# A change to a kernel

A Trainium2 kernel in Tile for eight cores. Each change is traced through the code before it is run; then its result is given, and at the end why.

## The inputs

From the reference program:

~~~python
D_MODEL = 2048
BATCH = 1
SEQ = 256
DEPTH = 2
HEAD_DIM = 128
A_HEADS = 6
A_HALF = HEAD_DIM // 2
A_WIDTH = A_HEADS * HEAD_DIM
B_HEADS = 6
B_WIDTH = B_HEADS * HEAD_DIM
B_Q_RANK = 512
B_KV_RANK = 256
IDX_HEADS = 16
IDX_DIM = 64
TOPK_MAX = 256
C_GROUPS = 4
C_GROUP_DIM = 128
C_WIDTH = C_GROUPS * C_GROUP_DIM
CHUNK = 128
MIX_WIDTH = A_WIDTH + B_WIDTH + C_WIDTH
IN_SIZES = (A_WIDTH, A_WIDTH, A_WIDTH, B_Q_RANK, B_KV_RANK, IDX_DIM, IDX_HEADS, C_WIDTH, C_WIDTH)
IN_COLS = sum(IN_SIZES)
MEM_LEN = 256
X_HEADS = 4
X_DIM = 128
FFN_HIDDEN = ((-(-8 * D_MODEL // 3) + 255) // 256) * 256
REL_BUCKETS = 32
REL_MAX_DIST = 128
REL_HEADS = A_HEADS + B_HEADS
Q_BLOCK = 128
EPS = 1e-6
kernel_name = "hybrid_diffattn_dsa_gmlp_block"
_drawn_inputs = setup_float32
def setup_float32(seed: int = 0) -> dict:
    key = jax.random.key(0)
    ks = iter(jax.random.split(key, 40))
    f32 = jnp.float32
    def nrm(shape, scale):
        return jax.random.normal(next(ks), shape, f32) * scale
    def gain(shape):
        return 1.0 + 0.05 * jax.random.normal(next(ks), shape, f32)
    L = DEPTH
    return {
        "x": nrm((BATCH, SEQ, D_MODEL), 1.0),
        "mem": nrm((BATCH, MEM_LEN, D_MODEL), 1.0),
        "rel_bias": nrm((REL_BUCKETS, REL_HEADS), 0.5),
        "mix_pre_g": gain((L, D_MODEL)),
        "mix_post_g": gain((L, D_MODEL)),
        "w_in": nrm((L, D_MODEL, IN_COLS), D_MODEL ** -0.5),
        "w_out": nrm((L, MIX_WIDTH, D_MODEL), MIX_WIDTH ** -0.5),
        "a_lambda": nrm((L, 4, A_HALF), 0.1),
        "a_sub_g": gain((L, HEAD_DIM)),
        "b_cq_g": gain((L, B_Q_RANK)),
        "b_ckv_g": gain((L, B_KV_RANK)),
        "b_w_uq": nrm((L, B_Q_RANK, B_HEADS, HEAD_DIM), B_Q_RANK ** -0.5),
        "b_w_qidx": nrm((L, B_Q_RANK, IDX_HEADS, IDX_DIM), B_Q_RANK ** -0.5),
        "b_w_uk": nrm((L, B_KV_RANK, B_HEADS, HEAD_DIM), B_KV_RANK ** -0.5),
        "b_w_uv": nrm((L, B_KV_RANK, B_HEADS, HEAD_DIM), B_KV_RANK ** -0.5),
        "c_ln_g": gain((L, C_WIDTH)),
        "c_ln_b": nrm((L, C_WIDTH), 0.02),
        "c_w_s": nrm((L, C_GROUPS, CHUNK, CHUNK), CHUNK ** -0.5),
        "c_b_s": 1.0 + nrm((L, C_GROUPS, CHUNK), 0.1),
        "x_pre_g": gain((L, D_MODEL)),
        "x_post_g": gain((L, D_MODEL)),
        "mem_g": gain((L, D_MODEL)),
        "x_wq": nrm((L, D_MODEL, X_HEADS, X_DIM), D_MODEL ** -0.5),
        "x_wkv": nrm((L, D_MODEL, 2, X_HEADS, X_DIM), D_MODEL ** -0.5),
        "x_wo": nrm((L, X_HEADS, X_DIM, D_MODEL), (X_HEADS * X_DIM) ** -0.5),
        "f_pre_g": gain((L, D_MODEL)),
        "f_post_g": gain((L, D_MODEL)),
        "f_w_gu": nrm((L, D_MODEL, 2, FFN_HIDDEN), D_MODEL ** -0.5),
        "f_w_down": nrm((L, FFN_HIDDEN, D_MODEL), FFN_HIDDEN ** -0.5),
    }
def setup_float32(seed=0):
    import zlib
    import numpy as np
    out = dict(_drawn_inputs(seed))
    spreads = {}
    factors = {'c_ln_g': 2.936, 'c_ln_b': 6.375, 'b_ckv_g': 3.322}
    for name, (base, spread) in spreads.items():
        noise = np.random.default_rng([zlib.crc32(name.encode()), seed]).standard_normal(out[name].shape)
        drawn = base * np.exp(spread * noise) if base else spread * noise
        out[name] = __import__('jax').numpy.asarray(drawn.astype(out[name].dtype))
    for name, factor in factors.items():
        out[name] = (out[name] * factor).astype(out[name].dtype)
    return out
def setup_inputs():
    return {k: jnp.asarray(v).astype(jnp.bfloat16) for k, v in setup_float32(0).items()}
~~~

## The kernel

This version passes the check below. Parts that the changes do not touch are left out, as marked.

~~~python
import math
import numpy as np
import concourse.bass as bass
from concourse import mybir
F32 = mybir.dt.float32
F16 = mybir.dt.float16
I32 = mybir.dt.int32
BF = mybir.dt.bfloat16
ALU = mybir.AluOpType
ACTF = mybir.ActivationFunctionType
AX = mybir.AxisListType
GROUPS = [list(range(8))]
NEG = -1.0e30
EPS = 1e-6
GC1 = 0.044715
GC0 = math.sqrt(2.0 / math.pi)
def input_shard_spec():
    ax = ("core_a", "core_b", "hbm")
    return {
        "x": (None, ax, None),
        "mem": (None, ax, None),
        "w_out": (None, None, ax),
        "f_w_gu": (None, None, None, ax),
        "f_w_down": (None, ax, None),
        "x_wkv": (None, None, "core_a", ("core_b", "hbm"), None),
    }
def _bucket_table():
    u = np.arange(512)
    dist = 255 - u
    n = np.maximum(dist, 0)
    nf = np.maximum(n, 1).astype(np.float32)
    large = 16 + (np.log(nf / np.float32(16)) / np.float32(math.log(8.0)) * np.float32(16)).astype(np.int32)
    b = np.where(n < 16, n, np.minimum(large, 31))
    oh = np.zeros((32, 512), np.float32)
    oh[b, u] = 1.0
    neg = np.zeros((12, 512), np.float32)
    neg[:, dist < 0] = NEG
    return oh, neg
def kernel(tc, ins, outs):
# ... lines 40 to 42 left out
    V, A, GP = nc.vector, nc.scalar, nc.gpsimd
# ... lines 44 to 67 left out
    LB = 32 * 513 + 512
    LA = 128 * 513 + 512
    tabB = nc.dram_tensor("tabB", [6, LB], BF)
    tabA = nc.dram_tensor("tabA", [1, LA], BF)
    import contextlib
    with contextlib.ExitStack() as es:
# ... lines 74 to 78 left out
        s1 = es.enter_context(tc.sbuf_pool(name="s1", bufs=1))
        pp = es.enter_context(tc.psum_pool(name="pp", bufs=8))
        def ps(dt=F32):
            return pp.tile([128, 512 if dt == F32 else 1024], dt, tag="ps", name="ps", bufs=7)
        def pl_():
            return pp.tile([128, 512], F32, tag="pl", name="pl", bufs=1)
        def mm(o, l, r, start, stop):
            nc.tensor.matmul(o, l, r, start=start, stop=stop)
        def chain(o, terms):
            n = len(terms)
            for i, (l, r) in enumerate(terms):
                mm(o, l, r, i == 0, i == n - 1)
        def PR(P2):
            return ((0, 0), (0, 1), (1, 0)) if P2 == 2 else ((0, 0),)
        xown = s1.tile([32, 2048], BF, tag="nrec", name="xown")
        sync.dma_start(out=xown[:], in_=ins["x"][0])
        identf = cst.tile([128, 128], F32, name="identf")
        sync.dma_start(out=identf[:], in_=d_id[:, :])
        g0 = s1.tile([32, 128], BF, tag="g0", name="g0")
        sync.dma_start(out=g0[:], in_=ins["mix_pre_g"][:, :].rearrange("l (r p) -> (l r) p", p=128))
        identb = cst.tile([128, 128], BF, name="identb")
        V.tensor_copy(identb[:], identf[:])
        identh = cst.tile([128, 128], F16, name="identh")
        GP.tensor_copy(identh[:], identf[:])
        def ones_tile(val, name, dt=F32):
            t = cst.tile([128, 128], dt, name=name)
            GP.memset(t[:], val)
            return t
# ... lines 107 to 109 left out
        onesr = cst.tile([1, 128], F32, name="onesr")
        GP.memset(onesr[:], 1.0)
        epsr = cst.tile([1, 32], F32, name="epsr")
        GP.memset(epsr[:], EPS)
        junk = cst.tile([1, 32], F32, name="junk")
        A.square(junk[:], epsr[:])
        def warm(rhs, n):
            p = ps()
            for _ in range(n):
                mm(p[:, 0:256], identb[:], rhs, True, True)
        G = cst.tile([128, 256], F32, name="G")
        GO = dict(mix_pre=(0, 16), mix_post=(32, 16), x_pre=(64, 16), x_post=(96, 16), cq=(128, 4), ckv=(136, 2), lng=(140, 4), lnb=(148, 4), sub=(156, 1),
                  f_pre=(160, 16), f_post=(192, 16), mem=(224, 16))
        def gcol(l, name):
            o, K = GO[name]
            return G[:, o + l * K:o + (l + 1) * K]
        def bg(l, name):
            return gcol(l, name).unsqueeze(2).broadcast_to([128, GO[name][1], 32])
        def load_win(l):
            w = w2.tile([128, 16, 618], BF, name=f"win{l}", offset=0)
# ... lines 130 to 132 left out
            def ld(c0, n, off, ks=(0, 8)):
                for k0 in ks:
                    sync.dma_start(out=w[:, k0:k0 + 8, c0:c0 + n],
                                   in_=wi[k0 * 128:(k0 + 8) * 128, bass.ds(off, n)].rearrange("(k p) c -> p k c", p=128))
            def first(i):
                if i == 0:
                    ld(256, 128, toff)
                else:
                    ld(512, 64, pid * 64 + 3664)
                    ld(576, 42, pid * 42 + 2816)
            def rest(i, after, ks=(0, 8)):
                c0, off = ((0, h * 128), (128, h * 128 + 768), (384, h * 128 + 1536))[i]
                if after is not None:
                    for k0 in ks:
                        gate(w[0:1, k0, c0:c0 + 1], after)
                ld(c0, 128, off, ks)
            return w, first, rest
        def load_b1(l, after):
            qx = w2.tile([128, 4, 1024], BF, name=f"qx{l}", offset=25920)
            if after is not None:
                gate(qx[0:1, 0, 0:1], after)
            sync.dma_start(out=qx[:], in_=ins["b_w_qidx"][l].rearrange("(k p) g d -> p k (g d)", p=128))
            return qx
        def load_uk(l, after):
            uk = w2.tile([128, 2, 768], BF, name=f"uk{l}", offset=34112)
            if after is not None:
                gate(uk[0:1, 0, 0:1], after)
            sync.dma_start(out=uk[:], in_=ins["b_w_uk"][l].rearrange("(k p) h d -> p k (h d)", p=128))
            return uk, w2.tile([128, 6, 256], BF, name=f"ukT{l}", offset=40256)
        def load_uq(l, after):
            uq = w2.tile([128, 4, 768], BF, name=f"uq{l}", offset=19776)
            if after is not None:
                gate(uq[0:1, 0, 0:1], after)
            sync.dma_start(out=uq[:], in_=ins["b_w_uq"][l].rearrange("(k p) h d -> p k (h d)", p=128))
            return uq
        def load_uv(l, after):
            uv = w2.tile([128, 2, 768], BF, name=f"uv{l}", offset=37184)
            if after is not None:
                gate(uv[0:1, 0, 0:1], after)
            sync.dma_start(out=uv[:], in_=ins["b_w_uv"][l].rearrange("(k p) h d -> p k (h d)", p=128))
            return uv
        def make_ukT(uk, ukT):
            for q, pt in enumerate((ps(BF), ps(BF))):
                for hh in range(3):
                    for rb in range(2):
                        nc.tensor.transpose(pt[:, (hh * 2 + rb) * 128:(hh * 2 + rb + 1) * 128], uk[:, rb, (q * 3 + hh) * 128:(q * 3 + hh + 1) * 128], identb[:])
                yield lambda q=q, pt=pt: A.copy(ukT[:, q * 3:q * 3 + 3, :].rearrange("p h r -> p (h r)"), pt[:, 0:768])
        def load_out(l, after):
            w = wp.tile([128, 16, 256], BF, tag="wout", name="wout")
            if after is not None:
                gate(w[0:1, 0, 0:1], after)
            sync.dma_start(out=w[:], in_=ins["w_out"][l].rearrange("(k p) c -> p k c", p=128))
            return w
        def load_wkv(l, after):
            w = wp.tile([128, 16, 128], BF, tag="wkv", name="wkv")
            if after is not None:
                gate(w[0:1, 0, 0:1], after)
            sync.dma_start(out=w[:], in_=ins["x_wkv"][l].rearrange("(k p) a b e -> p k (a b e)", p=128))
            return w
        def load_x(l, g0, g1, g2):
            wq = big.tile([128, 16, 512], BF, tag="xg", name="wq")
            wo = big.tile([128, 4, 2048], BF, tag="wo", name="wo")
# ... lines 195 to 206 left out
        def gate(dst, src):
            GP.tensor_copy(dst, src)
        def load_f(l, after):
            gu = []
            for q in range(4):
                g = w2.tile([128, 4, 1408], BF, name=f"gu{l}_{q}", offset=q * 11264)
                gate(g[0:1, 0, 0:1], after)
                sync.dma_start(out=g[:], in_=ins["f_w_gu"][l, q * 512:(q + 1) * 512].rearrange("(k p) c f -> p k (c f)", p=128))
                gu.append(g)
            return gu
        def load_d(l, after):
            d0 = big.tile([128, 4, 2048], BF, tag="wo", name="dn0")
            gate(d0[0:1, 0, 0:1], after)
            gate(d0[0:1, 2, 0:1], after)
            for k0 in (0, 2):
                sync.dma_start(out=d0[:, k0:k0 + 2, :], in_=ins["f_w_down"][l, k0 * 128:k0 * 128 + 256, :].rearrange("(k p) d -> p k d", p=128))
            d1 = big.tile([128, 2, 2048], BF, tag="mBg", name="dn1")
            gate(d1[0:1, 0, 0:1], after)
            gate(d1[0:1, 1, 0:1], after)
            sync.dma_start(out=d1[:, 0, :], in_=ins["f_w_down"][l, 512:640, :])
            sync.dma_start(out=d1[0:64, 1, :], in_=ins["f_w_down"][l, 640:704, :])
            return d0, d1
        class Block:
            def __init__(self, dsts):
                self.cm = tc.collective(replica_groups=GROUPS, shared_outs=[d for d in dsts], sems=len(dsts))
                self.cc = self.cm.__enter__()
                self.left = list(self.cc.sems)
            def _do(self, dst, src, **kw):
                r = self.left.pop(0)
                inc = self.cc.remote_dma_broadcast_einops(dst, src, remote_sem=r, **kw)
                self.cc.wait_inc(r, inc, acquire=[dst])
            def gather(self, dst, src):
                self._do(dst, src, repeat="R p f -> S p R f")
            def a2a(self, dst, src):
                self._do(dst, src, rearrange="R p S f -> S p R f")
            def close(self):
                assert not self.left
                self.cm.__exit__(None, None, None)
        def rpow_ops(out_, x, V=V):
            n = x.shape[-1]
            y = st.tile([128, 32], F32, tag="nwt_y", name="nwt_y", bufs=4)[:, 0:n]
            a = st.tile([128, 32], F32, tag="nwt_a", name="nwt_a", bufs=4)[:, 0:n]
            b = st.tile([128, 32], F32, tag="nwt_b", name="nwt_b", bufs=4)[:, 0:n]
            K, S1, S2, S3 = -0.8854068918443446, 2.962670158893355, 3.4810908023523335, 2.45271783684787
            ops = [lambda: V.tensor_scalar(out=y.bitcast(I32), in0=x.bitcast(I32), scalar1=-0.5, scalar2=float(0x5F1FFFF9), op0=ALU.mult, op1=ALU.add)]
            if V is GP:
                ops += [lambda: GP.tensor_tensor(out=a, in0=y, in1=y, op=ALU.mult),
                        lambda: GP.tensor_tensor(out=a, in0=a, in1=x, op=ALU.mult),
                        lambda: GP.tensor_scalar(out=b, in0=a, scalar1=K, scalar2=S1, op0=ALU.mult, op1=ALU.add),
                        lambda: GP.tensor_tensor(out=b, in0=b, in1=a, op=ALU.mult),
                        lambda: GP.tensor_scalar(out=b, in0=b, scalar1=K, scalar2=S2, op0=ALU.mult, op1=ALU.add),
                        lambda: GP.tensor_tensor(out=b, in0=b, in1=a, op=ALU.mult),
                        lambda: GP.tensor_scalar(out=b, in0=b, scalar1=K, scalar2=S3, op0=ALU.mult, op1=ALU.add),
                        lambda: GP.tensor_tensor(out=out_, in0=b, in1=y, op=ALU.mult)]
            else:
                ops += [lambda: V.scalar_tensor_tensor(out=a, in0=y, scalar=K, in1=y, op0=ALU.mult, op1=ALU.mult),
                        lambda: V.tensor_tensor(out=a, in0=a, in1=x, op=ALU.mult),
                        lambda: V.scalar_tensor_tensor(out=b, in0=a, scalar=S1, in1=a, op0=ALU.add, op1=ALU.mult),
                        lambda: V.scalar_tensor_tensor(out=b, in0=b, scalar=S2, in1=a, op0=ALU.add, op1=ALU.mult),
                        lambda: V.scalar_tensor_tensor(out=out_, in0=b, scalar=S3, in1=y, op0=ALU.add, op1=ALU.mult)]
            return ops
        def rpow(out_, x):
            for f in rpow_ops(out_, x):
                f()
        def rms_sum(src3, ones):
            K = src3.shape[1]
            p = ps()
            mm(p[:, 0:32], onesr[:], epsr[:], True, False)
            sq = s1.tile([128, 16, 32], F32, tag="sq", name="sq")
            red = st.tile([128, 2, 32], F32, tag="red", name="red")
            nh = 2 if K == 16 else 1
            for i in range(nh):
                a, b = i * K // nh, (i + 1) * K // nh
                A.square(sq[:, a:b, :], src3[:, a:b, :])
                V.tensor_reduce(out=red[:, i, :], in_=sq[:, a:b, :].rearrange("p k t -> p t k"), axis=AX.X, op=ALU.add)
                mm(p[:, 0:32], ones[:], red[:, i, :], False, i == nh - 1)
            return p
        def rms_scale(src3, ones):
            p = rms_sum(src3, ones)
            r = st.tile([128, 32], F32, tag="rsc", name="rsc", bufs=3)
            rpow(r[:], p[:, 0:32])
            return r
        def bt(r, K):
            return r[:].unsqueeze(1).broadcast_to([128, K, 32])
        def norm_split(src3, l, gname, s16, P2, E=None):
            for ops in norm_phases(src3, l, gname, s16, P2, E):
                for f in ops:
                    f()
        def norm_phases(src3, l, gname, s16, P2, E=None, E2=None, RP=None):
            u = s1.tile([128, 16, 32], F32, tag="u", name="u")
            (E or GP).tensor_tensor(out=u[:], in0=src3, in1=bg(l, gname), op=ALU.mult)
            p = rms_sum(src3, ones2048)
            r = st.tile([128, 32], F32, tag="rsc", name="rsc", bufs=3)
            if RP is None:
                yield rpow_ops(r[:], p[:, 0:32])
            else:
                yield
                ms_ = st.tile([128, 32], F32, tag="rms", name="ms_", bufs=1)
                A.copy(ms_[:], p[:, 0:32])
                yield rpow_ops(r[:], ms_[:], RP)
            E2 = E2 or V
            E2.tensor_tensor(out=s16[:, 0], in0=u[:], in1=bt(r, 16), op=ALU.mult)
            if P2 == 2:
                w = s1.tile([128, 16, 32], F32, tag="dx", name="u2")
                (GP if E2 is GP else E or GP).tensor_tensor(out=w[:], in0=u[:], in1=bt(r, 16), op=ALU.mult)
                E2.tensor_sub(s16[:, 1], w[:], s16[:, 0])
        class Residual:
            def __init__(self, l, gname, E=None):
                self.l, self.gname, self.E = l, gname, E or GP
                self.u = s1.tile([128, 16, 32], F32, tag="u", name="u")
                self.sq = s1.tile([128, 16, 32], F32, tag="sq", name="sq")
                self.red = st.tile([128, 2, 32], F32, tag="red", name="red")
            def half(self, i, d):
                g = gcol(self.l, self.gname)[:, 8 * i:8 * i + 8].unsqueeze(2).broadcast_to([128, 8, 32])
                self.E.tensor_tensor(out=self.u[:, 8 * i:8 * i + 8], in0=d, in1=g, op=ALU.mult)
                A.square(self.sq[:, 8 * i:8 * i + 8], d)
                V.tensor_reduce(out=self.red[:, i, :], in_=self.sq[:, 8 * i:8 * i + 8].rearrange("p k t -> p t k"), axis=AX.X, op=ALU.add)
            def finish(self, h):
                self.p = ps()
                mm(self.p[:, 0:32], onesr[:], epsr[:], True, False)
                for i in range(2):
                    mm(self.p[:, 0:32], ones2048[:], self.red[:, i, :], False, i == 1)
                r = st.tile([128, 32], F32, tag="rsc", name="rsc", bufs=3)
                rpow(r[:], self.p[:, 0:32])
                for i in (0, 8):
                    V.tensor_tensor(out=self.u[:, i:i + 8], in0=self.u[:, i:i + 8], in1=bt(r, 8), op=ALU.mult)
                    V.tensor_add(h[:, i:i + 8], h[:, i:i + 8], self.u[:, i:i + 8])
        def split_ps(dst, p, P2, scale=None):
            if scale is None:
                A.copy(dst(0), p)
                if P2 == 2:
                    V.tensor_sub(dst(1), p, dst(0))
            else:
                A.mul(dst(0), p, scale)
                if P2 == 2:
                    V.scalar_tensor_tensor(out=dst(1), in0=p, scalar=scale, in1=dst(0), op0=ALU.mult, op1=ALU.subtract)
        def softmax(p_ps, rows, n, e):
            m = st.tile([128, 2], F32, tag="sm_m", name="sm_m")
            V.tensor_reduce(out=m[0:rows, 0:1], in_=p_ps, axis=AX.X, op=ALU.max, negate=True)
            A.activation(e, p_ps, ACTF.Exp, bias=m[0:rows, 0:1], accum_out=m[0:rows, 1:2])
            r = st.tile([128, 1], F32, tag="sm_r", name="sm_r")
            V.reciprocal(r[0:rows, :], m[0:rows, 1:2])
            return r
        def ident_for(dt):
            return identf if dt == F32 else identh
        h = cst.tile([128, 16, 32], F32, name="h")
        memT = cst.tile([128, 16, 32], F32, name="memT")
        def to_T(src, dst):
            pt = ps(BF)
            for k in range(16):
                nc.tensor.transpose(pt[:, k * 32:(k + 1) * 32], src[:, k * 128:(k + 1) * 128], identb[0:32, 0:32])
            V.tensor_copy(dst[:], pt[:, 0:512].rearrange("p (k t) -> p k t", k=16))
        to_T(xown, h)
        pt = ps(BF)
        nc.tensor.transpose(pt[:, 0:32], g0[:], identb[0:32, 0:32])
        V.tensor_copy(G[:, 0:32], pt[:, 0:32])
        W = {}
        W["win"], win_first, W["win_rest"] = load_win(0)
        win_first(0)
        g_pid = GP.partition_id()
        gA = s1.tile([128, 128], BF, tag="gA", name="gA")
        gB = s1.tile([128, 128], BF, tag="gB", name="gB")
        full = dict(mix_post="mix_post_g", x_pre="x_pre_g", x_post="x_post_g", cq="b_cq_g", ckv="b_ckv_g", lng="c_ln_g", lnb="c_ln_b", sub="a_sub_g",
                    f_pre="f_pre_g", f_post="f_post_g", mem="mem_g")
        for tl, base, names in ((gB, 160, ("mem", "f_pre", "f_post")), (gA, 32, ("mix_post", "x_pre", "x_post", "cq", "ckv", "lng", "lnb", "sub"))):
            for n in names:
                o, K = GO[n]
                sync.dma_start(out=tl[o - base:o - base + 2 * K, :], in_=ins[full[n]][:, :].rearrange("l (r p) -> (l r) p", p=128))
        memown = s1.tile([32, 2048], BF, tag="vh", name="memown")
        sync.dma_start(out=memown[:], in_=ins["mem"][0])
        rb_b = s1.tile([32, 16], BF, name="rb_b")
        GP.dma_start(out=rb_b[:, 0:12], in_=ins["rel_bias"][:, :])
        GP.dma_start(out=rb_b[:, 12:13], in_=ins["rel_bias"][:, bass.ds(g_pid % 6, 1)])
        ohf = s1.tile([32, 512], F32, tag="cvc", name="ohf")
        GP.dma_start(out=ohf[:], in_=d_tab[:, 0:512])
        negt = s1.tile([32, 512], F32, tag="osend", name="negt")
        GP.dma_start(out=negt[:], in_=d_tab[:, 512:1024])
        cc32 = cst.tile([128, 304], F32, name="cc32")
        GP.dma_start(out=cc32[:], in_=d_cc[bass.ds(g_pid, 1), :, :].rearrange("o p f -> (o p) f"))
        cd32 = s1.tile([32, 640], F32, tag="mh", name="cd32")
        GP.dma_start(out=cd32[:], in_=d_cd[bass.ds(g_pid, 1), :, :].rearrange("o p f -> (o p) f"))
        lamt = s1.tile([128, 8, 64], BF, tag="at", name="lamt")
        GP.dma_start(out=lamt[:], in_=ins["a_lambda"][:, :, :].rearrange("l a d -> (l a d)").partition_broadcast(128))
        trow = (g_pid & 3) * 32
        ws = s1.tile([32, 8, 128], BF, tag="ck", name="ws")
        GP.dma_start(out=ws[:], in_=ins["c_w_s"][:, :, bass.ds(trow, 32), :].rearrange("l g t s -> t (l g) s"))
        bs = s1.tile([128, 8, 32], BF, tag="bs", name="bs")
        def small_prep():
            for tl, base, n in ((gB, 160, 96), (gA, 32, 126)):
                pt = ps(BF)
                nc.tensor.transpose(pt[:, 0:n], tl[0:n, :], identb[0:n, 0:n])
                V.tensor_copy(G[:, base:base + n], pt[:, 0:n])
            to_T(memown, memT)
            CT["e4"] = cc32[:, 0:256].rearrange("p (a b) -> p a b", a=2)
            CT["sel"] = cc32[:, 256:288]
            CT["hm"] = cc32[:, 288:304]
            cb = cst.tile([32, 640], BF, name="cb")
            A.copy(cb[:], cd32[:])
            CT["caus"] = cb[:, 0:256]
            CT["chm"] = cb[:, 256:512]
            CT["rep"] = cb[:, 512:640]
        def bias_tables():
            ohb = s1.tile([32, 512], BF, tag="acc", name="ohb")
            GP.tensor_copy(ohb[:], ohf[:])
            pt = ps()
            mm(pt[0:6, :], rb_b[:, 6:12], ohb[:], True, True)
            tB = s1.tile([6, 512], BF, tag="work", name="tB")
            V.tensor_add(tB[:], pt[0:6, :], negt[0:6, :])
            pt = ps()
            mm(pt[0:1, :], rb_b[:, 12:13], ohb[:], True, True)
            tA = s1.tile([1, 512], BF, tag="kidT", name="tA")
            V.tensor_add(tA[:], pt[0:1, :], negt[0:1, :])
            return tA, tB
        def bias_load(tA, tB):
            sync.dma_start(out=tabB[:, 0:32 * 513].rearrange("h (i u) -> h i u", u=513)[:, :, 0:512],
                           in_=tB[:].unsqueeze(1).broadcast_to([6, 32, 512]))
            sync.dma_start(out=tabA[:, 0:128 * 513].rearrange("h (i u) -> h i u", u=513)[:, :, 0:512],
                           in_=tA[:].unsqueeze(1).broadcast_to([1, 128, 512]))
        def bias_read():
            biasB = cst.tile([128, 2, 256], BF, name="biasB")
            boff = 255 - pid * 32
            for hh in range(6):
                sync.dma_start(out=biasB[(hh % 4) * 32:(hh % 4) * 32 + 32, hh // 4, :],
                               in_=tabB[hh, bass.ds(boff, 32 * 512)].rearrange("(i u) -> i u", u=512)[:, 0:256])
            biasA = cst.tile([128, 2, 256], BF, name="biasA")
            for t in range(2):
                o = 255 - 128 * t
                sync.dma_start(out=biasA[:, t, :], in_=tabA[0, o:o + 128 * 512].rearrange("(i u) -> i u", u=512)[:, 0:256])
            return biasA, biasB
        def prep_scalars():
            res = []
            wm2 = s1.tile([32, 2, 4, 2, 128], BF, tag="vh", name="wm2")
            lp = s1.tile([128, 4, 64], F32, tag="lp", name="lp")
            V.tensor_tensor(out=lp[:], in0=lamt[:, 0:8:2, :], in1=lamt[:, 1:8:2, :], op=ALU.mult)
            ls = s1.tile([128, 4], F32, tag="ls", name="ls")
            V.tensor_reduce(out=ls[:], in_=lp[:], axis=AX.X, op=ALU.add)
            le = s1.tile([128, 4], F32, tag="le", name="le")
            A.activation(le[:], ls[:], ACTF.Exp)
            for l in range(2):
                lam_init = 0.8 - 0.6 * math.exp(-0.3 * l)
                nlam = cst.tile([128, 1], F32, name=f"nlam{l}")
                V.scalar_tensor_tensor(out=nlam[:], in0=le[:, 2 * l + 1:2 * l + 2], scalar=-lam_init, in1=le[:, 2 * l:2 * l + 1], op0=ALU.add, op1=ALU.subtract)
                subg = cst.tile([128, 1], F32, name=f"subg{l}")
                V.tensor_scalar(out=subg[:], in0=gcol(l, "sub"), scalar1=1.0 - lam_init, scalar2=None, op0=ALU.mult)
                wm = wm2[:, l]
                for hf in range(2):
                    V.tensor_tensor(out=wm[:, :, hf, :], in0=ws[:, 4 * l:4 * l + 4], in1=CT["chm"][:, hf * 128:(hf + 1) * 128].unsqueeze(1).broadcast_to([32, 4, 128]), op=ALU.mult)
                res.append((nlam, subg, wm))
            return res
        def prep_spatial(pre):
            wmTs = []
            pt = ps(BF)
            for l in range(2):
                nlam, subg, wm = pre[l]
                for g in range(4):
                    for hf in range(2):
                        o = l * 256 + (hf * 4 + g) * 32
                        nc.tensor.transpose(pt[:, o:o + 32], wm[:, g, hf, :], identb[0:32, 0:32])
            for l in range(2):
                wmT = cst.tile([128, 2, 4, 32], BF, name=f"wmT{l}")
                A.copy(wmT[:].rearrange("p a g t -> p (a g t)"), pt[:, l * 256:(l + 1) * 256])
                wmTs.append(wmT)
            yield
            pt = ps()
            for l in range(2):
                wmT = wmTs[l]
                for hf in range(2):
                    mm(pt[:, l * 128:(l + 1) * 128], ones1[:], wmT[:, hf].rearrange("p g t -> p (g t)"), hf == 0, hf == 1)
            for l in range(2):
                nlam, subg, wm = pre[l]
                wmT = wmTs[l]
                Z = cst.tile([128, 4, 32], F32, name=f"Z{l}")
                V.tensor_tensor(out=Z[:], in0=pt[:, l * 128:(l + 1) * 128].rearrange("p (g t) -> p g t", g=4), in1=bg(l, "lnb"), op=ALU.mult)
                V.tensor_add(Z[:], Z[:], bs[:, 4 * l:4 * l + 4])
                PREP[l] = (nlam, subg, wmT, Z)
        CT = {}
        win_first(1)
        def load_bs(after):
            gate(bs[0:1, 0, 0:1], after)
            for q in range(8):
                sync.dma_start(out=bs[:, q, :], in_=ins["c_b_s"][q // 4, q % 4, bass.ds((pid & 3) * 32, 32)].partition_broadcast(128))
        def gelu_ops(dst, x, shape):
            n = int(np.prod(shape[1:]))
            t1 = s1.tile([128, 128], F32, tag="ge1", name="ge1")
            t2 = s1.tile([128, 128], F32, tag="ge2", name="ge2")
            v1 = t1[0:shape[0], 0:n]
            v2 = t2[0:shape[0], 0:n]
            if len(shape) == 3:
                v1 = v1.rearrange("p (a b) -> p a b", a=shape[1])
                v2 = v2.rearrange("p (a b) -> p a b", a=shape[1])
            return [lambda: A.square(v1, x),
                    lambda: V.tensor_scalar(out=v1, in0=v1, scalar1=GC1, scalar2=1.0, op0=ALU.mult, op1=ALU.add),
                    lambda: V.tensor_tensor(out=v1, in0=v1, in1=x, op=ALU.mult),
                    lambda: A.activation(v2, v1, ACTF.Tanh, scale=GC0),
                    lambda: V.scalar_tensor_tensor(out=v1, in0=v2, scalar=1.0, in1=x, op0=ALU.add, op1=ALU.mult),
                    lambda: V.tensor_scalar(out=dst, in0=v1, scalar1=0.5, scalar2=None, op0=ALU.mult)]
        def gelu(dst, x, shape):
            for f in gelu_ops(dst, x, shape):
                f()
        def mem_norm(l):
            P2 = 2 if l == 0 else 1
            mh = s1.tile([128, 2, 16, 32], F16, tag="mh", name="mh")
            return mh, norm_phases(memT[:], l, "mem", mh, P2, V, GP if l == 0 else V, GP if l == 0 else None)
        def mem_send(P2, p, kva, blk, kvs):
            split_ps(lambda a: kvs[:, a, :], p[:, 0:256], P2)
            if P2 == 2:
                blk.gather(kva[:].rearrange("p r a m -> p r (a m)"), kvs[:].rearrange("p a m -> p (a m)"))
            else:
                blk.gather(kva[:, :, 0, :], kvs[:, 0, :])
        def mem_T(P2, kva):
            for hh in range(4):
                pt = ps(F16)
                for a in range(P2):
                    for b in range(2):
                        nc.tensor.transpose(pt[:, (a * 2 + b) * 128:(a * 2 + b + 1) * 128], kva[:, 4 + hh, a, b * 128:(b + 1) * 128], identh[:])
                A.copy(kva[:, 4 + hh, 0:P2, :].rearrange("p a m -> p (a m)"), pt[:, 0:256 * P2])
        PREP = [None, None]
        mh = None
        for l in range(2):
            P2 = 2 if l == 0 else 1
            SD = F32 if l == 0 else F16
            if l == 0:
                win, win_rest = W["win"], W["win_rest"]
            else:
                win, win_first, win_rest = load_win(l)
                win_first(0)
                win_first(1)
            if l == 0:
                mcm = es.enter_context(contextlib.ExitStack())
                mcm.enter_context(tc.manual_schedule(engines={mybir.EngineType.PE, mybir.EngineType.DVE, mybir.EngineType.Activation, mybir.EngineType.Pool}))
            xs = st.tile([128, 2, 16, 32], F16, tag="xsrc", name="xs")
            norm_split(h[:], l, "mix_pre", xs, 2, V if l == 0 else None)
            xg = big.tile([128, 2, 8, 16, 32], F16, tag="xg", name="xg")
            mg = big.tile([128, 2, 8, 16, 32], F16, tag="wo", name="mg")
            trec = s1.tile([128, 8, 32], F32, tag="trec", name="trec")
            nrec = s1.tile([128, 8, 2, 106], F32, tag="nrec", name="nrec")
            kva = cst.tile([128, 8, 2, 256], F16, name="kva", tag="kva")
            mA = big.tile([128, 8, 2, 256], F16, tag="mA", name="mA")
            mCg = big.tile([128, 8, 2, 4, 32], F16, tag="mCg", name="mCg")
            mBg = big.tile([128, 8, 2, 6, 32], F16, tag="mBg", name="mBg")
            orec = s1.tile([128, 8, 2, 32], F32, tag="orec", name="orec")
            blk = Block([xg[:], xg[:], trec[:], nrec[:]] + [mg[:]] * P2 + [mBg[:], mCg[:], mA[:], kva[:], orec[:]])
            for a in range(2):
                blk.gather(xg[:, a].rearrange("p r k t -> p r (k t)"), xs[:, a].rearrange("p k t -> p (k t)"))
            warm(xs[:, 0, 0:8, :], 8 if l == 0 else 20)
            g_hi = xg[0:1, 0, 0, 0, 0:1]
            qx = load_b1(l, g_hi if l == 0 else None)
            if l == 0:
                small_prep()
                tA_, tB_ = bias_tables()
            def projp(p, c0, M, a, ks=range(16)):
                for k in ks:
                    mm(p[0:M, 0:256], win[:, k, c0:c0 + M], xg[:, a, :, k, :], a == 0 and k == 0, a == 1 and k == 15)
            if l == 0:
                win_rest(0, g_hi)
                uk, ukT = load_uk(0, g_hi)
                PRE = prep_scalars()
            pT, pn = ps(), ps()
            for p_, c0, M in ((pT, 256, 128), (pn, 512, 106)) if l == 0 else ((pn, 512, 106), (pT, 256, 128)):
                projp(p_, c0, M, 0)
            projp(pn, 512, 106, 1)
            nT = s1.tile([128, 256], F32, tag="nT", name="nT")
            A.copy(nT[0:106, :], pn[0:106, 0:256])
            projp(pT, 256, 128, 1, range(4))
            pn2 = ps()
            for tt in range(2):
                nc.tensor.transpose(pn2[:, tt * 106:(tt + 1) * 106], nT[0:106, tt * 128:(tt + 1) * 128], identf[0:106, 0:106])
            projp(pT, 256, 128, 1, range(4, 16))
            tsend = s1.tile([128, 8, 32], F32, tag="mAs", name="tsend")
            if l == 0:
                mh, mph = mem_norm(0)
                next(mph)
                psp = prep_spatial(PRE)
            cqn = s1.tile([128, 4, 32], F32, tag="cqn", name="cqn")
            cqs = s1.tile([128, 2, 4, 32], F16, tag="cqs", name="cqs")
            nsend = s1.tile([128, 2, 106], F32, tag="nsend", name="nsend")
            cvr = s1.tile([128, 2, 64], F32, tag="mCs", name="cvr")
            pn3 = pn2[:, 0:212].rearrange("p (a f) -> p a f", a=2)
            A.copy(cvr[:], pn3[:, :, 0:64])
            V.tensor_copy(nsend[:, :, 0:42], pn3[:, :, 64:106])
            go = gelu_ops(nsend[:, :, 42:106], cvr[:], [128, 2, 64])
            for f in go[0:4]:
                f()
            A.copy(tsend[:].rearrange("p s t -> p (s t)"), pT[:, 0:256])
            if l == 0:
                next(psp)
            blk.a2a(trec[:], tsend[:])
            for f in go[4:]:
                f()
            blk.gather(nrec[:].rearrange("p r a f -> p r (a f)"), nsend[:].rearrange("p a f -> p (a f)"))
            g_n = nsend[0:1, 0, 42:43] if l == 0 else None
            if l == 0:
                load_bs(g_n)
            else:
                uk, ukT = load_uk(1, None)
                win_rest(0, None)
            uq = load_uq(l, g_n)
            win_rest(1, g_n)
            if l == 0:
                gate(tA_[0:1, 0:1], tA_[0:1, 0:1])
                bias_load(tA_, tB_)
            win_rest(2, g_n)
            uv = load_uv(l, g_n)
            if l == 0:
                biasA, biasB = bias_read()
            if l == 0:
                wkv = load_wkv(l, g_n)
                wout = load_out(l, nrec[0:1, 0, 0, 0:1])
            else:
                wkv, wout = W["wkv"], W["wout"]
            AD = F32 if l == 0 else F16
# ... lines 618 to 620 left out
            def fill(p_, c0, n):
                for _ in range(min(n, len(todo[c0]))):
                    a, k = todo[c0].pop(0)
                    mm(p_[:, 0:256], win[:, k, c0:c0 + 128], xg[:, a, :, k, :], a == 0 and k == 0, a == P2 - 1 and k == 15)
# ... lines 625 to 628 left out
            sqq = s1.tile([128, 16, 32], F32, tag="sq", name="sqq")
            redq = st.tile([128, 2, 32], F32, tag="red", name="redq")
# ... lines 631 to 636 left out
            gcu = s1.tile([128, 4, 32], F32, tag="gcu", name="gcu")
# ... lines 638 to 643 left out
            qi = s1.tile([128, 8, 32], F32, tag="qi", name="qi")
            A.copy(qi[:].rearrange("p j t -> p (j t)"), pidx[:, 0:256])
            kid = s1.tile([128, 2, 2, 64], F32, tag="kid", name="kid")
            V.tensor_copy(kid[:, :, :, 0:38], nrec[:, 6, :, 4:42].unsqueeze(2).broadcast_to([128, 2, 2, 38]))
            V.tensor_copy(kid[:, :, :, 38:64], nrec[:, 7, :, 0:26].unsqueeze(2).broadcast_to([128, 2, 2, 26]))
            cat = s1.tile([128, 2, 256], F32, tag="cat", name="cat")
# ... lines 650 to 664 left out
            wpr = s1.tile([128, 16], F32, tag="wpr", name="wpr")
            V.tensor_tensor(out=wpr[:], in0=pw[:, 0:16], in1=CT["hm"], op=ALU.mult)
            kidT = s1.tile([128, 256], F32, tag="kidT", name="kidT")
            V.tensor_copy(kidT[:], pk2)
            prq = pidx[:, 256:288]
            mm(prq[:, 0:32], onesr[:], epsr[:], True, False)
            mm(prq[:, 0:32], ones512[:], redq[:, 0, :], False, True)
            fill(pq, 0, 4)
            wrow = s1.tile([128, 2, 2], F32, tag="wrow", name="wrow")
            V.tensor_reduce(out=wrow[:], in_=wpr[:].rearrange("p (h j par) -> p par h j", h=2, j=4), axis=AX.X, op=ALU.add)
            cs = st.tile([128, 2], F32, tag="cs", name="cs")
            for tt in range(2):
                cj = st.tile([128, 256], F32, tag="sm_s", name="cj")
                A.activation(cj[:], cat[:, tt, :], ACTF.Square, accum_out=cs[:, tt:tt + 1])
            csum = s1.tile([128, 2], F32, tag="csum", name="csum")
            nmean = s1.tile([128, 2], F32, tag="nmean", name="nmean")
            b3 = s1.tile([128, 2], F32, tag="b3", name="b3")
            nb = s1.tile([128, 2], F32, tag="nb", name="nb")
            cval = [nrec[:, :, tt, 42:106] for tt in range(2)]
            def c_junk():
                return s1.tile([128, 8, 64], F32, tag="cvc", name="cjk")
# ... lines 686 to 689 left out
            for half in range(2):
                for par in range(2):
                    b0 = par * 64
                    mm(pds[(half, par)][:, 0:256], qi[b0:b0 + 64, half * 4:half * 4 + 4, :], kidT[b0:b0 + 64, :], True, True)
            fill(pq, 0, 32)
            qA = s1.tile([128, 256], AD, tag="qA", name="qA")
            V.tensor_scalar(out=cs[:], in0=cs[:], scalar1=1.0 / 256, scalar2=EPS, op0=ALU.mult, op1=ALU.add)
            rq = st.tile([128, 32], F32, tag="rsc", name="rsc", bufs=3)
# ... lines 698 to 700 left out
            rqs = st.tile([128, 32], F32, tag="rqs", name="rqs")
# ... lines 702 to 704 left out
            for par in range(2):
                rl = s1.tile([128, 256], F32, tag=("pT", "ol0")[par], name="rl")
                A.activation(rl[:], pds[(1, par)][:, 0:256], ACTF.Relu)
                ac = s1.tile([128, 256], F32, tag=("atT", "acc")[par], name="ac")
# ... lines 709 to 717 left out
            ck = s1.tile([128, 2, 2, 256], F16, tag="ck", name="ck")
# ... lines 719 to 730 left out
            qb = s1.tile([128, 2, 192], F16, tag="qb", name="qb")
# ... lines 732 to 736 left out
            qlf = s1.tile([128, 2, 192], F32, tag="qlf", name="qlf")
            ql = s1.tile([128, 2, 2, 192], F16, tag="ql", name="ql")
            kA = s1.tile([128, 256], AD, tag="kA", name="kA")
            work = s1.tile([32, 256], F32, tag="work", name="work")
            mx = s1.tile([32, 8, 8], F32, tag="mx", name="mx")
            cur = psc[0:32, 0:256]
            def a_logits(t, m):
                n = 128 * (t + 1)
                p = ps()
                mm(p[:, 0:n], identb[:], biasA[:, t, 0:n], True, False)
                mm(p[:, 0:n], qA[m * 64:(m + 1) * 64, t * 128:(t + 1) * 128], kA[m * 64:(m + 1) * 64, 0:n], False, True)
                return p
            rows_of = (128, 64)
            vh = s1.tile([128, 2, 2, 512], F16, tag="vh", name="vh")
            for i in range(8):
                if i == 1:
# ... lines 753 to 759 left out
                    ckT = s1.tile([128, 2, 2, 256], F16, tag="ckT", name="ckT")
                    for a in range(P2):
                        p = ps(F16)
                        for rb in range(2):
                            for tt in range(2):
                                nc.tensor.transpose(p[:, (rb * 2 + tt) * 128:(rb * 2 + tt + 1) * 128], ck[:, a, tt, rb * 128:(rb + 1) * 128], identh[:])
                        A.copy(ckT[:, a].rearrange("p b s -> p (b s)"), p[:, 0:512])
                    if l == 1:
                        A.copy(kA[:], pk[:, 0:256])
# ... lines 769 to 775 left out
                if i in (2, 3):
                    rb = i - 2
                    V.scalar_tensor_tensor(out=qlf[:, rb].rearrange("p (h t) -> p h t", t=32), in0=pql[:, rb * 192:(rb + 1) * 192].rearrange("p (h t) -> p h t", t=32),
                                           scalar=gcol(l, "ckv")[:, rb:rb + 1], in1=bt(rqs, 6), op0=ALU.mult, op1=ALU.mult)
                if i == 3:
                    A.copy(ql[:, 0], qlf[:])
                    if P2 == 2:
                        GP.tensor_sub(ql[:, 1], qlf[:], ql[:, 0])
                    for tt in range(2):
                        A.activation(c_junk()[:], cval[tt], ACTF.Square, bias=nmean[:, tt:tt + 1], accum_out=b3[:, tt:tt + 1])
# ... lines 786 to 789 left out
                if i < 7:
                    V.match_replace(out=work[:], in_to_replace=mx[:, i, :], in_values=cur, imm_value=-3.0e38)
                    cur = work[:]
            seln = s1.tile([32, 256], BF, tag="seln", name="seln")
            V.tensor_scalar(out=seln[:], in0=psc[0:32, 0:256], scalar1=mx[:, 7, 7:8], scalar2=NEG, op0=ALU.is_lt, op1=ALU.mult)
# ... lines 795 to 798 left out
            for sel in (pairs[0:2], pairs[2:3]):
                for rt in range(2):
# ... lines 801 to 804 left out
                    for a, b in sel:
                        for rb in range(2):
                            mm(p[0:rows, 0:256], ql[:, a, rb, rt * 128:rt * 128 + rows], ckT[:, b, rb, :], False, False)
            if l == 0:
                fill(pk, 128, 32)
                A.copy(kA[:], pk[:, 0:256])
            else:
                fill(pv, 384, 16)
                vT = s1.tile([128, 256], AD, tag="nT", name="vT")
                A.copy(vT[:], pv[:, 0:256])
                vA = s1.tile([128, 2, 128], AD, tag="vA", name="vA")
# ... lines 816 to 819 left out
            cvcs = [s1.tile([128, 512], F32, tag=("cvc", "u")[tt], name="cvc") for tt in range(2)]
# ... lines 821 to 834 left out
            def sm_max(p_ps, rows):
                m = st.tile([128, 2], F32, tag="sm_n", name="sm_n", bufs=8)
                V.tensor_reduce(out=m[0:rows, 0:1], in_=p_ps, axis=AX.X, op=ALU.max, negate=True)
                return m
            nlam, subg = PRE[l][0:2]
            at = s1.tile([128, 2, 256], SD, tag="at", name="at")
            eps_a = st.tile([128, 2], F32, tag="epsa", name="eps_a")
            def a_max(t):
                n = 128 * (t + 1)
                return [sm_max(pa[(t, m)][:, 0:n], 128) for m in range(2)]
            def a_exp(t, m2):
                n = 128 * (t + 1)
                es_ = []
                for m in range(2):
                    e = st.tile([128, 256], F32, tag=f"ea{m}", name="ea")
                    A.activation(e[:, 0:n], pa[(t, m)][:, 0:n], ACTF.Exp, bias=m2[m][:, 0:1], accum_out=m2[m][:, 1:2])
                    es_.append(e)
                return es_
            def a_comb(t, m2, es_):
                n = 128 * (t + 1)
                r2 = st.tile([128, 1], F32, tag="r2", name="r2")
                V.reciprocal(r2[:], m2[1][:, 1:2])
                V.tensor_scalar(out=r2[:], in0=r2[:], scalar1=nlam[:, 0:1], scalar2=m2[0][:, 1:2], op0=ALU.mult, op1=ALU.mult)
                V.scalar_tensor_tensor(out=at[:, t, 0:n], in0=es_[1][:, 0:n], scalar=r2[:, 0:1], in1=es_[0][:, 0:n], op0=ALU.mult, op1=ALU.add)
                V.scalar_tensor_tensor(out=eps_a[:, t:t + 1], in0=m2[0][:, 1:2], scalar=EPS, in1=m2[0][:, 1:2], op0=ALU.mult, op1=ALU.mult)
# ... lines 860 to 868 left out
            for rt in range(2):
                rows = rows_of[rt]
                e = st.tile([128, 256], F32, tag="eb", name="eb")
                A.activation(e[0:rows, :], plg[rt][0:rows, 0:256], ACTF.Exp, bias=ms[rt][0:rows, 0:1], accum_out=ms[rt][0:rows, 1:2])
                es_b.append(e)
            for rt in range(2):
                rows = rows_of[rt]
                e = es_b[rt]
                r_ = st.tile([128, 1], F32, tag="sm_r", name="sm_r")
                V.reciprocal(r_[0:rows, :], ms[rt][0:rows, 1:2])
                e2 = e if SD == F32 else st.tile([128, 256], F16, tag="eb2", name="eb2")
# ... lines 880 to 889 left out
            pT_ = s1.tile([128, 2, 2, 192], F16, tag="pT", name="pT")
# ... lines 891 to 908 left out
            atT = s1.tile([128, 384], SD, tag="atT", name="atT")
            def at_T():
                nc.tensor.transpose(pA[:, 128:256], at[:, 1, 0:128], idt[:])
                nc.tensor.transpose(pA[:, 256:384], at[:, 1, 128:256], idt[:])
                nc.tensor.transpose(pA[:, 0:128], at[:, 0, 0:128], idt[:])
# ... lines 914 to 922 left out
            y = s1.tile([128, 4, 32], F32, tag="y", name="y")
# ... lines 924 to 926 left out
            mCs = s1.tile([128, 2, 4, 32], F16, tag="mCs", name="mCs")
# ... lines 928 to 931 left out
            ol = [s1.tile([128, 2, 192], F16, tag=f"ol{rb}", name="ol") for rb in range(2)]
# ... lines 933 to 938 left out
            mBs = s1.tile([128, 2, 6, 32], F16, tag="nsend", name="mBs")
            split_ps(lambda a: mBs[:, a].rearrange("p h t -> p (h t)"), pUV[:, 0:192], P2)
            blk.gather(mBg[:, :, 0:P2].rearrange("p r a k t -> p r (a k t)"), mBs[:, 0:P2].rearrange("p a k t -> p (a k t)"))
            if l == 0:
                vT = s1.tile([128, 256], AD, tag="nT", name="vT")
                A.copy(vT[:], pv[:, 0:256])
                vA = s1.tile([128, 2, 128], AD, tag="vA", name="vA")
# ... lines 946 to 955 left out
            def kvf(n):
                for _ in range(min(n, len(kvt))):
                    mm(mem_kv_p[:, 0:256], *kvt.pop(0))
            oq = st.tile([128, 256], F32, tag="sm_s", name="oq")
            oss = st.tile([128, 2], F32, tag="oss", name="oss")
            oN = st.tile([128, 256], SD, tag="ea0", name="oN")
# ... lines 962 to 964 left out
            def proj(gi):
                grp = [(k, a) for k in ((12, 13, 14, 15), (6, 7, 8, 9, 10, 11), (0, 1, 2, 3, 4, 5))[gi] for a in range(P2)]
                for j in range(2):
                    for n, (k, a) in enumerate(grp):
                        rhs = mA[:, k, a, :] if k < 6 else (mBg[:, :, a, k - 6, :] if k < 12 else mCg[:, :, a, k - 12, :])
                        mm(pj[j][:, 0:256], wout[:, k, j * 128:(j + 1) * 128], rhs, gi == 0 and n == 0, gi == 2 and n == len(grp) - 1)
# ... lines 971 to 982 left out
            mAs = s1.tile([128, 2, 256], F16, tag="mAs", name="mAs")
# ... lines 984 to 988 left out
            osend = s1.tile([128, 8, 2, 32], F32, tag="osend", name="osend")
            kvs = s1.tile([128, 2, 256], F16, tag="acc", name="kvs")
# ... lines 991 to 1006 left out
            hs = st.tile([128, 2, 16, 32], F16, tag="xsrc", name="hs")
# ... lines 1008 to 1017 left out
            qx_ = s1.tile([128, 2, 128], F16, tag="cqn", name="qx_")
# ... lines 1019 to 1022 left out
            e = st.tile([128, 256], F32, tag="eb", name="ex")
            r_ = softmax(pl[:, 0:256], 128, 256, e[:])
            e2 = e if SD == F32 else st.tile([128, 256], F16, tag="eb2", name="ex2")
# ... lines 1026 to 1029 left out
            pxT = s1.tile([128, 2, 2, 128], F16, tag="kid", name="pxT")
# ... lines 1031 to 1034 left out
            os_ = s1.tile([128, 2, 128], F16, tag="cqs", name="os_")
# ... lines 1036 to 1047 left out
            fs = st.tile([128, 2, 16, 32], F16, tag="xsrc", name="fs")
            norm_split(h[:], l, "f_pre", fs, P2)
            fg = big.tile([128, 2, 8, 16, 32], F16, tag="xg", name="fg")
            NC = 8 if l == 0 else 4
            RD = F32 if l == 0 else F16
            CH = 16 // NC
            precs = []
            t8 = cst.tile([128, 4, 8, CH, 32], RD, name="prec8", tag="kva")
            precs += [t8[:, i] for i in range(4)]
            if NC == 8:
                t4 = big.tile([128, 2, 8, CH, 32], RD, name="prec4", tag="mCg")
                precs += [t4[:, i] for i in range(2)]
                precs += [s1.tile([128, 8, CH, 32], RD, tag=tg, name="prec2")[:] for tg in ("cat", "ck")]
# ... lines 1061 to 1068 left out
            aT = big.tile([128, 6, 2, 256], F16, tag="mA", name="aT")
            for i in range(6):
                M = 128 if i < 5 else 64
# ... lines 1072 to 1081 left out
                th = st.tile([128, 256], F32, tag="ea0", name="th")
# ... lines 1083 to 1088 left out
            dsum = s1.tile([128, 16, 32], F32, tag="dx", name="dsum")
            res = Residual(l, "f_post")
            waiting = []
            def dsum_step():
                q, prec = waiting.pop(0)
                V.tensor_reduce(out=dsum[:, q * CH:(q + 1) * CH, :].rearrange("p k t -> p (k t)"), in_=prec.rearrange("p r k t -> p (k t) r"), axis=AX.X, op=ALU.add)
                if (q + 1) * CH in (8, 16):
                    i = (q + 1) * CH // 8 - 1
                    res.half(i, dsum[:, 8 * i:8 * i + 8])
            for q4 in range(16 // CH):
                part = s1.tile([128, 8, CH, 32], RD, tag=("osend", "orec")[q4 % 2], name="part")
                pds = [ps() for _ in range(CH)]
                for ig in (range(0, 5), range(5, 6)):
                    for kk in range(CH):
                        d = q4 * CH + kk
                        for i in ig:
                            M = 128 if i < 5 else 64
# ... lines 1106 to 1118 left out
        hb = s1.tile([32, 2048], BF, tag="vh", name="hb")
        hg = w2.tile([32, 2, 8, 1024], BF, name="hg", offset=0)
# ... lines 1121 to 1134 left out
~~~

## The check

Each version is built for the chip and then run in the instruction-level simulator with its race detector on. The run must end, and the outputs must be finite and agree with the reference within bounds. A version can fail by a data race, a semaphore race, a deadlock, NaN or inf, wrong values, a read of memory that it has not written, or a refusal by the build. The simulator fills memory that was never written with NaN and refuses most reads of bytes that still belong to an earlier tile. Tile gives a tile its slot at its first write; tiles of one tag take their slots in the order in which the code first writes them, while other ready work may be reordered; a deadlock over slots is found when the kernel is built.

## Change 1, to the kernel above

~~~diff
--- before.py
+++ after.py
@@ -410,11 +410,11 @@
             GP.tensor_copy(ohb[:], ohf[:])
             pt = ps()
             mm(pt[0:6, :], rb_b[:, 6:12], ohb[:], True, True)
-            tB = s1.tile([6, 512], BF, tag="work", name="tB")
+            tB = s1.tile([6, 512], BF, tag="ckT", name="tB")
             V.tensor_add(tB[:], pt[0:6, :], negt[0:6, :])
             pt = ps()
             mm(pt[0:1, :], rb_b[:, 12:13], ohb[:], True, True)
-            tA = s1.tile([1, 512], BF, tag="kidT", name="tA")
+            tA = s1.tile([1, 512], BF, tag="qlf", name="tA")
             V.tensor_add(tA[:], pt[0:1, :], negt[0:1, :])
             return tA, tB
         def bias_load(tA, tB):
~~~

### Trace

1. The diff has two hunks, both inside `bias_tables`.
 - `tB`, [6, 512] BF, moves from tag `work` to tag `ckT` in pool `s1` (bufs=1).
 - `tA`, [1, 512] BF, moves from tag `kidT` to tag `qlf` in the same pool.
 Names, shapes, dtypes, engines and DRAM targets are unaltered; no PSUM bank or explicit semaphore is touched.

2. Space. `tB` and `tA` take 512 x 2 = 1024 bytes per partition each. The slot of `ckT` is sized by [128,2,2,256] F16 = 2048 bytes; that of `qlf` by [128,2,192] F32 = 1536 bytes. Both newcomers fit. The old tags keep `work` [32,256] F32 = 1024 bytes and `kidT` [128,256] F32 = 1024 bytes, so neither shrinks. The sum over the pool stays as it was.

3. Who owns the slots first? `bias_tables()` runs once, at `l == 0`, before the layer body reaches `ckT = s1.tile(...)` at `i == 1` or `qlf[:, rb]` at i = 2. In the printed lines, no earlier tile carries either tag; xown, memown, ohf, negt, cd32, lamt, ws and ohb use nrec, vh, cvc, osend, mh, at, ck and acc. So `tB` and `tA` are the first tenants, written by `V.tensor_add(tB[:], ...)` and `V.tensor_add(tA[:], ...)`. Other tenants in the left-out lines cannot be seen.

4. Operands of the two adds. Each has one PSUM input, `pt[0:6, :]` or `pt[0:1, :]`, and one SBUF input, `negt[0:6, :]` or `negt[0:1, :]`, all from partition 0; the output is bf16 in SBUF. The Trainium skill allows one PSUM tensor input on VectorE. The tag alters only the address along the free dimension, so this is legal.

5. Last reads of the two tiles. After `win_rest(1, g_n)`, the code does `gate(tA_[0:1, 0:1], tA_[0:1, 0:1])` on Pool, then `bias_load` with two sync DMAs reading `tB` into `tabB` and `tA` into `tabA`. `bias_read` reads only the DRAM tables. Could a new tenant overwrite the rows while those DMAs still read? `ckT` is first written by `A.copy(ckT[:, a]...)`, and its slot needs the release of `tB`, which depends on every accessor, the DMA included. `qlf` is first written by `V.scalar_tensor_tensor(out=qlf[:, rb]...)` and likewise waits for the release of `tA`. The Trainium skill says a DMA's data has landed once its full increment arrives; Tile emits that wait. The overlap is ordered.

6. Can that wait become a cycle? The engines PE, DVE, Activation and Pool are in manual order.
 - ACT waits at `ckT` (i = 1) for the `tabB` DMA; DVE waits at `qlf` (i = 2) for the `tabA` DMA.
 - Ahead of them in the code stand the sync loads of `uk`, `bs`, `uq` and win parts 0 and 1. Their gates are Pool copies from `g_hi` and `g_n = nsend[0:1, 0, 42:43]`; `nsend` comes from the last gelu op on DVE.
 - All those producers precede the index loop in code, and none reads `ckT` or `qlf`.
 - The weight targets in `w2` do not collide: win ends at 16*618*2 = 19776, uq runs 19776 to 25920, qx to 34112, uk to 37184.
 Previously DVE waited for the `tA` DMA earlier, at `V.tensor_copy(kidT[:], pk2)`. The new waits fall at i = 1 and i = 2, with `work` waiting formerly at i = 0. The waiting write is later for `kidT`'s replacement, so no edge runs backwards.

7. Are the later tenants fully written? For l = 0, P2 = 2, the loop writes a = 0 and a = 1, 512 F16 values each, covering `ckT`. For l = 1 only a = 0 is written, and `PR(1)` names only (0,0), if the left-out `pairs` line follows it; the diff does not alter that. `qlf` receives rb = 0 at i = 2 and rb = 1 at i = 3 before `A.copy(ql[:, 0], qlf[:])`: 2 x 192 columns, on all partitions.

8. The freed tags. `kidT` is now first written by the V copy of all 256 columns before the matmuls read it. `work` is first written whole, [32,256], by `match_replace` at i = 0, before `cur = work[:]` makes it an input at i = 1. Nothing relied on old contents of `tA` or `tB`.

9. Second layer. `bias_tables` is not called at l = 1, and `biasA`, `biasB` lie in `cst`. The tags `ckT` and `qlf` then rotate only between their own tiles.

10. Weighing. The riskiest new access is `A.copy(ckT[:, a]...)` over the bytes the broadcast DMA of `tB` reads, closed by the slot release that depends on `in_=tB[:]...` in `bias_load`. Residual risk is a left-out tile with one of these tags ahead of the DMA. The forecast is that the version passes.

Verdict before the run: it passes the check (chance of passing: 96 in 100).

### Result

The version passed the check.

## Why change 1 passed

A near version was refused by the build:

~~~text
ValueError: Not enough space for pool "s1" with 62.28125 kb per partition, max_allocated=0 in MemoryType.SB. There was 60.90625 kb per partition left
Pool allocated at kernel.py:90
~~~

From that version to this one:

~~~diff
--- before.py
+++ after.py
@@ -411,9 +411,9 @@
             pt = ps()
             mm(pt[0:6, :], rb_b[:, 6:12], ohb[:], True, True)
-            tB = s1.tile([6, 512], BF, tag="tB", name="tB")
+            tB = s1.tile([6, 512], BF, tag="ckT", name="tB")
             V.tensor_add(tB[:], pt[0:6, :], negt[0:6, :])
             pt = ps()
             mm(pt[0:1, :], rb_b[:, 12:13], ohb[:], True, True)
-            tA = s1.tile([1, 512], BF, tag="tA", name="tA")
+            tA = s1.tile([1, 512], BF, tag="qlf", name="tA")
             V.tensor_add(tA[:], pt[0:1, :], negt[0:1, :])
             return tA, tB
~~~

The pool has one slot per tag, sized to the largest tile of that tag, so a tile borrows a tag at no cost in space if it fits, and safely if its last reader finishes before the next tenant's first write. Both hold here. `tB` and `tA` need 512 x 2 = 1024 bytes; `ckT` is sized by [128, 2, 2, 256] F16 at 2048 bytes and `qlf` by [128, 2, 192] F32 at 1536 bytes, so the pool does not grow.

The easiest place to break is reuse while the sync DMAs of `bias_load` still read the rows (`in_=tB[:].unsqueeze(1)...`, `in_=tA[:].unsqueeze(1)...`). Those calls stand before `ckT = s1.tile(...)` and the first `qlf[:, rb]` write, and Tile makes each new tenant wait for all accessors of the old one. Nothing those DMAs need comes from `ckT` or `qlf`, so no cycle forms.

The near version gave the tiles their own tags, `tag="tB"` and `tag="tA"`. The build refused `s1`: 62.28125 kb wanted, 60.90625 kb left, a shortfall of 1.375 kb. Two extra slots of 1024 bytes each are 2 kb; dropping them leaves 60.28125 kb, which fits with 0.625 kb to spare. The two tag lines are the only difference.

On a chip. No chip run of this version is shown, and a pass in the simulator leaves that open.

The trace in hindsight. The forecast was right. Steps 2, 5 and 6 decided it: size, ordered reuse, no cycle. Step 1 miscounts: the diff has one hunk with two changed lines, not two hunks; nothing rests on it. In step 6 the places of the waits are right: the old ones stood at the `kidT` copy before the loop and at `work` at i = 0, the new ones at i = 1 and i = 2, so each wait comes later in the printed order than the one it replaces. Steps 3 and 7 rested partly on left-out lines (other tenants, `pairs`); the pass settles those doubts for the simulator. The trace said the sum is unchanged without seeing how tight the pool is; the near message shows 0.625 kb of room.

To carry over. When a short-lived tile is moved to another tag of a one-slot pool, check that it fits the largest tile of that tag, that its last reader, a DMA included, is issued before the next tenant's first write, and that this reader needs nothing made after that write.
